# A change to a kernel

A Trainium2 kernel in Tile. Each change is traced through the code before it is run; then its result is given, and at the end why.

## The inputs

From the reference program:

~~~python
D_MODEL = 1024
BATCH = 1
SEQ = 512
DEPTH = 2
HEAD_DIM = 64
A_HEADS = 4
A_KV_HEADS = 2
B_HEADS = 6
C_HEADS = 6
D_MIX = (A_HEADS + B_HEADS + C_HEADS) * HEAD_DIM
D_FF = 2816
GRID_W = 64
ROPE_THETA = 10000.0
Q_BLOCK = 128
DIL_PAIRS = ((128, 1), (512, 4), (2048, 16))
REL_BUCKETS = 32
REL_MAX_DIST = 1024
CONV_K = 5
CHUNK = 64
NORM_EPS = 1e-6
NEG_INF = -1e30
A_QW = A_HEADS * HEAD_DIM
A_KVW = A_KV_HEADS * HEAD_DIM
B_W = B_HEADS * HEAD_DIM
C_W = C_HEADS * HEAD_DIM
IN_SIZES = (A_QW, A_KVW, A_KVW, B_W, B_W, B_W, C_W, C_W, C_W, C_W, 2 * C_HEADS, 2 * C_HEADS)
N_IN = sum(IN_SIZES)
IN_SPLITS = [int(s) for s in np.cumsum(IN_SIZES)[:-1]]
kernel_name = 'hymba_style_hybrid_encoder'
F32 = jnp.float32
_drawn_inputs = setup_inputs
def setup_inputs(seed: int = 0) -> dict:
    key = jax.random.key(seed)
    ks = iter(jax.random.split(key, 40))
    L = DEPTH
    def nrm(shape, scale):
        return jax.random.normal(next(ks), shape, F32) * scale
    def gain(shape):
        return 1.0 + 0.02 * jax.random.normal(next(ks), shape, F32)
    x = nrm((BATCH, SEQ, D_MODEL), 1.0)
    rel_bias = nrm((REL_BUCKETS, B_HEADS), 0.5)
    ffn1_norm = gain((L, D_MODEL))
    ffn1_w_gate = nrm((L, D_MODEL, D_FF), D_MODEL ** -0.5)
    ffn1_w_up = nrm((L, D_MODEL, D_FF), D_MODEL ** -0.5)
    ffn1_w_down = nrm((L, D_FF, D_MODEL), D_FF ** -0.5)
    mix_norm = gain((L, D_MODEL))
    w_in = nrm((L, D_MODEL, N_IN), D_MODEL ** -0.5)
    a_q_norm = gain((L, HEAD_DIM))
    a_k_norm = gain((L, HEAD_DIM))
    b_q_norm = gain((L, HEAD_DIM))
    b_k_norm = gain((L, HEAD_DIM))
    c_conv = nrm((L, CONV_K, 3 * C_W), CONV_K ** -0.5)
    c_A_log = jnp.log(jax.random.uniform(next(ks), (L, 2, C_HEADS), F32, 1.0, 16.0))
    dt = jnp.exp(jax.random.uniform(next(ks), (L, 2, C_HEADS), F32, math.log(1e-3), math.log(1e-1)))
    c_dt_bias = dt + jnp.log(-jnp.expm1(-dt))
    c_out_norm = gain((L, HEAD_DIM))
    w_out = nrm((L, D_MIX, D_MODEL), D_MIX ** -0.5)
    ffn2_norm = gain((L, D_MODEL))
    ffn2_w_gate = nrm((L, D_MODEL, D_FF), D_MODEL ** -0.5)
    ffn2_w_up = nrm((L, D_MODEL, D_FF), D_MODEL ** -0.5)
    ffn2_w_down = nrm((L, D_FF, D_MODEL), D_FF ** -0.5)
    return {'x': x, 'rel_bias': rel_bias,
            'ffn1_norm': ffn1_norm, 'ffn1_w_gate': ffn1_w_gate, 'ffn1_w_up': ffn1_w_up, 'ffn1_w_down': ffn1_w_down,
            'mix_norm': mix_norm, 'w_in': w_in,
            'a_q_norm': a_q_norm, 'a_k_norm': a_k_norm, 'b_q_norm': b_q_norm, 'b_k_norm': b_k_norm,
            'c_conv': c_conv, 'c_A_log': c_A_log, 'c_dt_bias': c_dt_bias, 'c_out_norm': c_out_norm,
            'w_out': w_out,
            'ffn2_norm': ffn2_norm, 'ffn2_w_gate': ffn2_w_gate, 'ffn2_w_up': ffn2_w_up, 'ffn2_w_down': ffn2_w_down}
def setup_inputs(seed=0):
    import zlib
    import numpy as np
    out = dict(_drawn_inputs(seed))
    spreads = {}
    factors = {'ffn1_norm': 4.0,
     'mix_norm': 3.01,
     'a_q_norm': 8.0,
     'a_k_norm': 8.0,
     'b_q_norm': 8.0,
     'b_k_norm': 8.0,
     'c_out_norm': 5.896,
     'ffn2_norm': 5.136}
    for name, (base, spread) in spreads.items():
        noise = np.random.default_rng([zlib.crc32(name.encode()), seed]).standard_normal(out[name].shape)
        drawn = base * np.exp(spread * noise) if base else spread * noise
        out[name] = __import__('jax').numpy.asarray(drawn.astype(out[name].dtype))
    for name, factor in factors.items():
        out[name] = (out[name] * factor).astype(out[name].dtype)
    return out
~~~

## The kernel

This version passes the check below. Parts that the changes do not touch are left out, as marked.

~~~python
from contextlib import ExitStack, nullcontext
import math
import numpy as np
import concourse.bass as bass
import concourse.tile as tile
from concourse import mybir
F32 = mybir.dt.float32
F32R = mybir.dt.float32r
BF16 = mybir.dt.bfloat16
I32 = mybir.dt.int32
AF = mybir.ActivationFunctionType
ALU = mybir.AluOpType
AX = mybir.AxisListType.X
PSUM = bass.MemoryType.PSUM
DRAM = bass.MemoryType.DRAM
P = 128
T = 512
D = 1024
FF = 2816
KD = D // P
NT = T // P
NL = 2
# ... lines 23 to 30 stand in the diff
GATES, DECAYS = 5, 5
EPS = 1e-6
NEG = -1e30
NLINE = 2 * T - 1
NWIN = T + 3 * P
CONST_COLS = {}
_off = 0
# ... lines 38 to 57 left out
    same = (m // 64) == (j // 64)
# ... lines 59 to 96 left out
class Body:
# ... lines 98 to 111 left out
    def open_work(self):
        self.work = ExitStack()
        side = {"side": "right", "reuse_waits": "tile"}
# ... lines 115 to 120 left out
    def load_x(self):
        src = self.a["x"] if self.saved is None else self.saved
        self.x_scope = self.tc.tile_pool(name="x", bufs=KD, side="right", reuse_waits="tile")
# ... lines 124 to 151 left out
    def build_lines(self, ps=None):
        nc = self.nc
        self.line = self.dram.tile([6, P * (2 * T + 1)], F32, name="line")
        one = self.dram.tile([6, NLINE], F32, name="oneline")
        with self.tc.tile_pool(name="lines", bufs=1) as lp, (nullcontext(ps) if ps else self.banks("lp")) as ps:
# ... lines 157 to 164 left out
            row = lp.tile([6, NLINE], F32, name="row")
# ... lines 166 to 171 left out
        for h in range(6):
            dst = self.line[h:h + 1, :].rearrange("o (p n) -> (o p) n", n=2 * T + 1)[:, 0:NLINE]
            nc.scalar.dma_start(out=dst, in_=one[h:h + 1, :].to_broadcast([P, NLINE]))
    def weight(self, src, n, tiles=None):
        nc = self.nc
        if tiles is None:
            raw = self.wp.tile([P, n], F32, name="wraw", tag="wraw", bufs=2)
# ... lines 179 to 182 left out
        with self.tc.high_priority():
            nc.sync.dma_start(out=raw, in_=src)
            nc.scalar.activation(out=hi, in_=raw, func=AF.Copy)
            nc.vector.tensor_tensor(out=lo, in0=raw, in1=hi, op=ALU.subtract)
        return hi, lo
    def mm3(self, out, w, x, first, last):
        nc = self.nc
        nc.tensor.matmul(out=out, lhsT=w[0], rhs=x[0], start=first, stop=False)
        nc.tensor.matmul(out=out, lhsT=w[0], rhs=x[1], start=False, stop=False)
        nc.tensor.matmul(out=out, lhsT=w[1], rhs=x[0], start=False, stop=last)
    def rsqrt(self, y, v, t):
# ... lines 194 to 196 left out
        nc.vector.tensor_scalar(out=y.bitcast(I32), in0=t.bitcast(I32), scalar1=-1.0, scalar2=float(0x5F3759DF),
                                op0=ALU.mult, op1=ALU.add)
        for _ in range(3):
            nc.vector.tensor_tensor(out=t, in0=y, in1=y, op=ALU.mult)
            nc.vector.scalar_tensor_tensor(out=t, in0=t, scalar=-0.5, in1=v, op0=ALU.mult, op1=ALU.mult)
            nc.vector.scalar_tensor_tensor(out=y, in0=t, scalar=1.5, in1=y, op0=ALU.add, op1=ALU.mult)
    def norm_add(self, n, i):
# ... lines 204 to 207 left out
        n["hi"] = nc.scalar.activation(out=hi, in_=x, func=AF.Copy, scale=g)
        nc.vector.scalar_tensor_tensor(out=lo, in0=x, scalar=g, in1=hi, op0=ALU.mult, op1=ALU.subtract)
        n["x"].append((hi, lo))
        if i == 0:
            n["acc"] = self.npool.tile([P, T], F32, name="acc")
            nc.gpsimd.tensor_tensor(out=n["acc"], in0=x, in1=x, op=ALU.mult)
        else:
# ... lines 215 to 223 stand in the diff
                                 rhs=self.ones[:, 0:1], start=True, stop=True)
        v = self.npool.tile([P, NT], F32, name="nv")
        t = self.npool.tile([P, NT], F32, name="nt")
# ... lines 227 to 233 stand in the diff
        r = self.npool.tile([P, T], F32, name="rstd")
        nc.vector.tensor_copy(out=r, in_=pr)
        n["rstd"], n["rcol"] = r, col
    def banks(self, name):
        return self.tc.tile_pool(name=name, bufs=4, space=PSUM, reuse_waits="tile")
    def ffn(self, n, wgu, wd, nxt):
        nc, tc = self.nc, self.tc
        scope = lambda name, bufs: tc.tile_pool(name=name, bufs=bufs, reuse_waits="tile")
        with scope("fs", 2) as fs, scope("fh", max(FGROUPS)) as fh, self.banks("fp") as ps:
            f0 = 0
            for gi, ng in enumerate(FGROUPS):
                hs = []
                for f in range(f0, f0 + ng):
                    if self.hold and f == 3:
                        self.build_lines(ps)
                    pp = []
                    for which in range(2):
                        hold = self.tc.issue_after(self.hold) if self.hold and f + which == 1 else nullcontext()
                        with hold:
                            hi, lo = self.weight(wgu[f, :, which], D)
                        p = ps.tile([P, T], F32, name="pg", tag="mm")
                        pp.append(p)
                        for k in range(KD):
                            c = slice(k * P, k * P + P)
                            self.mm3(p, (hi[:, c], lo[:, c]), n["x"][k], k == 0, k == KD - 1)
                        if which == 0:
                            if f == 0:
                                self.norm_end(n, ps)
# ... lines 262 to 266 left out
                    nc.vector.tensor_tensor(out=h, in0=pp[1], in1=s, op=ALU.mult)
                    hh = fh.tile([P, T], F32R, name="hh")
                    hl = fh.tile([P, T], F32R, name="hl")
                    nc.scalar.activation(out=hh, in_=h, func=AF.Copy)
                    nc.vector.tensor_tensor(out=hl, in0=h, in1=hh, op=ALU.subtract)
                    hs.append((hh, hl))
                for dm in range(KD):
                    hi, lo = self.weight(wd[dm, :, f0 * P:(f0 + ng) * P], ng * P)
                    p = ps.tile([P, T], F32, name="pd", tag="mm")
                    for j in range(ng):
                        c = slice(j * P, j * P + P)
                        self.mm3(p, (hi[:, c], lo[:, c]), hs[j], j == 0, j == ng - 1)
                    nc.vector.scalar_tensor_tensor(out=self.x[dm], in0=p, scalar=0.5, in1=self.x[dm],
                                                   op0=ALU.mult, op1=ALU.add)
                    if gi == len(FGROUPS) - 1 and nxt is not None:
# ... lines 282 to 285 left out
    def mixer(self, n, l, sm, nxt):
        def scope(name, **kw):
            return self.tc.tile_pool(name=name, bufs=1, reuse_waits="tile", **kw)
        right = {"side": "right"}
        with scope("mix") as mp:
            m = Mixer(self, n, l, sm, mp)
            aux = scope("aux", space=PSUM)
            m.ps = aux.__enter__()
# ... lines 294 to 332 stand in the diff
                    self.open_work()
                    self.load_x()
                    with scope("outp", space=PSUM, **right) as pp:
                        m.project_out(pp, qkvp, nxt)
class Mixer:
# ... lines 338 to 344 stand in the diff
        hi, lo = w
        p = pp.tile([P, T], F32, name="pc", tag="mm", bufs=self.nmm)
        for kk in range(KD):
            c = slice(kk * rows, kk * rows + rows)
            self.k.mm3(p[0:rows], (hi[:, c], lo[:, c]), self.n["x"][kk], kk == 0, kk == KD - 1)
        return p
    def silu(self, pool, out, half, bufs=2):
        nc = self.nc
        t = pool.tile([P, T], F32, name="tanh", bufs=bufs)
        nc.scalar.activation(out=t, in_=half, func=AF.Tanh)
        nc.vector.scalar_tensor_tensor(out=out, in0=t, scalar=1.0, in1=half, op0=ALU.add, op1=ALU.mult)
    def conv(self, pp, pool, ct):
        k, nc, n = self.k, self.nc, self.n
        p = self.columns(pp, k.weight(k.a["w_c"][self.l, ct], D), P)
        xb = pool.tile([P, T + 4], F32, name="xb", bufs=2)
# ... lines 360 to 362 left out
        y = pool.tile([P, T], F32, name="cs", bufs=9)
        taps = self.sm["conv"] if ct < 6 else self.half
        w = lambda j: taps[:, ct * 5 + j:ct * 5 + j + 1]
        nc.scalar.activation(out=y, in_=xb[:, 0:T], func=AF.Copy, scale=w(0))
        for j in range(1, 5):
            nc.vector.scalar_tensor_tensor(out=y, in0=xb[:, j:j + T], scalar=w(j), in1=y, op0=ALU.mult, op1=ALU.add)
        if ct < 6:
            nc.scalar.activation(out=y, in_=y, func=AF.Silu)
        else:
            self.silu(pool, y, y)
        return y
# ... lines 374 to 380 stand in the diff
        nc.vector.tensor_tensor(out=ab, in0=p[0:24], in1=n["rstd"][0:24], op=ALU.mult)
        self.ab = ab
        pss = pp.tile([P, T], F32, name="pss")
        cs = []
        for ct in range(6):
            y = self.conv(pp, pool, ct)
            cs.append(y)
            sq = pool.tile([P, T], F32, name="sqc", bufs=2)
            nc.scalar.activation(out=sq, in_=y, func=AF.Square)
            for t in range(NT):
                for r in (0, 64):
                    nc.tensor.matmul(out=pss[r:r + 64, t * 12 + 2 * ct:t * 12 + 2 * ct + 2],
                                     lhsT=sq[:, t * P + r:t * P + r + 64], rhs=c["heads"], start=True, stop=True)
# ... lines 394 to 400 left out
        cs = [self.conv(pp, pool, ct) for ct in range(6, 9)]
        self.delta_values(cs)
    def project_z(self, pp, pool):
        k, nc, n = self.k, self.nc, self.n
        self.z = self.mp.tile([P, 3, T], F32, name="z")
        for j in range(3):
            p = self.columns(pp, k.weight(k.a["w_c"][self.l, 9 + j], D), P)
# ... lines 408 to 410 left out
    def delta_gates(self, pool):
        nc, mp, c, sm = self.nc, self.mp, self.c, self.sm
        ident = c["ident"]
        pt = self.aux("pabt")
# ... lines 415 to 422 left out
        sh = [P, m, 6]
        both = [P, 2, NT, 6]
# ... lines 425 to 466 left out
        self.step = mp.tile([P, 2, 8, 6], F32, name="step")
        self.lstep = mp.tile([P, 8, 2, 3], F32, name="lstep")
# ... lines 469 to 476 left out
    def delta_keys(self, pool, cs, pss):
        nc, mp, c, k = self.nc, self.mp, self.c, self.k
        self.kq = [mp.tile([P, 2, 8, 64], F32, name=f"kq{p}") for p in range(3)]
        ssq = pool.tile([P, NT, 12], F32, name="ssq")
        wide = pool.tile([P, NT, 32], F32, name="rq")
        nc.gpsimd.memset(wide, 0.0)
        rq = wide[:, :, 0:12]
        tmp = pool.tile([P, NT, 12], F32, name="rt")
        nc.vector.tensor_scalar(out=ssq, in0=pss[:, 0:48].rearrange("p (t h) -> p t h", h=12), scalar1=EPS, scalar2=None,
                                op0=ALU.add)
        k.rsqrt(rq, ssq, tmp)
        nc.vector.tensor_scalar(out=rq[:, :, 0:6], in0=rq[:, :, 0:6], scalar1=0.125, scalar2=None, op0=ALU.mult)
        rows = self.aux("prq")
        for t in range(NT):
            nc.tensor.transpose(out=rows[0:32, t * P:t * P + P], in_=wide[:, t], identity=c["ident"])
        both = pool.tile([64, T], F32R, name="rqr")
        nc.scalar.activation(out=both[0:32], in_=rows[0:32], func=AF.Copy)
        nc.vector.tensor_tensor(out=both[32:64], in0=rows[0:32], in1=both[0:32], op=ALU.subtract)
        chunks = lambda ap: ap.rearrange("p (c i) -> p c i", i=64)
        for a in range(2):
            for pr in range(3):
                ct = 3 * (1 - a) + pr
                p = self.aux("pR")
                nc.tensor.matmul(out=p, lhsT=k.pick[:, ct * P:ct * P + P], rhs=both, start=True, stop=True)
                nc.vector.tensor_tensor(out=self.kq[pr][:, a], in0=chunks(p), in1=chunks(cs[ct]), op=ALU.mult)
    def delta_updates(self, pool):
        nc, c = self.nc, self.c
        self.kd = [self.mp.tile([P, NT, 384], F32, name=f"kd{d}") for d in range(2)]
        hd = lambda ap: ap.rearrange("p (h d) -> p h d", d=64)
        for t in range(NT):
            p = self.aux("pt")
            for pr in range(3):
                nc.tensor.transpose(out=p[:, pr * P:pr * P + P], in_=self.kq[pr][:, 0, 2 * t:2 * t + 2].rearrange("p c i -> p (c i)"), identity=c["ident"])
            for d in range(2):
                tau = t if d == 0 else 3 - t
                nc.vector.tensor_tensor(out=hd(self.kd[d][:, t]), in0=hd(p[:, 0:384]),
                                        in1=self.ek[:, d, tau].unsqueeze(2).to_broadcast([P, 6, 64]), op=ALU.mult)
    def delta_values(self, cs):
        nc = self.nc
        self.vs = self.mp.tile([P, 8, 384], F32, name="vs")
        for t in range(NT):
            p = self.aux("pt")
            for pr in range(3):
                nc.tensor.transpose(out=p[:, pr * P:pr * P + P], in_=cs[pr][:, t * P:t * P + P], identity=self.c["ident"])
# ... lines 521 to 528 stand in the diff
        self.dec = []
        for t in range(NT):
            for d in range(2):
                sfx = "_f" if d == 0 else "_r"
                tau = t if d == 0 else 3 - t
                gt = dec.tile(sh, F32, name="gt", bufs=2)
                nc.gpsimd.tensor_tensor(out=gt, in0=self.g[:, d, tau].unsqueeze(2).to_broadcast(sh),
                                        in1=c["tri64" + sfx].unsqueeze(1).to_broadcast(sh), op=ALU.mult)
                pe = self.aux("pe")
# ... lines 538 to 540 left out
                nc.tensor.matmul(out=pv, lhsT=k.ident16, rhs=k.mask16[:, d].unsqueeze(1).to_broadcast(sh),
                                 start=False, stop=True)
                de = dec.tile(sh, F32, name="de", bufs=8)
                nc.scalar.activation(out=de, in_=pv, func=AF.Exp)
                db = dec.tile(sh, F32, name="db", bufs=8)
                nc.gpsimd.tensor_tensor(out=db, in0=de, in1=self.nbeta[:, d, tau].unsqueeze(2).to_broadcast(sh),
                                        op=ALU.mult)
                self.dec.append((de, db))
    def delta_systems(self):
        nc, mp = self.nc, self.mp
        self.Y = [mp.tile([P, NT, 6, 64], F32, name=f"Y{d}") for d in range(2)]
        self.A = [mp.tile([P, NT, 6, 64], F32, name=f"A{d}") for d in range(2)]
        for t in range(NT):
            for par in range(2):
                pgq = self.aux("pgq")
                hb = slice(64 * par, 64 * par + 64)
                for pr in range(3):
                    for hf in range(2):
                        kq = self.kq[pr]
                        nc.tensor.matmul(out=pgq[64 * hf:64 * hf + 64, pr * P:pr * P + P],
                                         lhsT=kq[hb, 0, 2 * t + hf], rhs=kq[hb, :, 2 * t + hf],
                                         start=True, stop=True)
                pv = pgq[:, 0:384].rearrange("p (h a i) -> p h a i", a=2, i=64)
                for d in range(2):
                    de, db = self.dec[2 * t + d]
                    nc.vector.tensor_tensor(out=self.Y[d][:, t, par::2], in0=pv[:, :, 0], in1=db[:, par::2], op=ALU.mult)
                    nc.vector.tensor_tensor(out=self.A[d][:, t, par::2], in0=pv[:, :, 1], in1=de[:, par::2], op=ALU.mult)
    def delta_solve(self, pool):
        nc, k = self.nc, self.k
        dma = nc.sync
        nb = NT * 6
        n96 = 4 * nb
        X = pool.tile([P, nb, 32], F32, name="X")
        block = lambda y, b: y[32 * b:32 * b + 32].rearrange("p t h i -> p (t h) i")[:, :, 32 * (b % 2):32 * (b % 2) + 32]
        fm = "b s j i -> (b s) j i"
# ... lines 576 to 590 stand in the diff
            shp = [n96, 2, na, nz]
# ... lines 592 to 610 stand in the diff
        parts = []
        for hf in range(2):
            for d in range(2):
                a, b = 64 * hf + 32 * d, 64 * hf + 32 * (1 - d)
                parts.append((self.Y[d], slice(a, a + 32), slice(b, b + 32), slice(32 * (1 - d), 32 * (1 - d) + 32)))
        turns = [(q, divmod(q, 6)) for q in range(12)]
        for tp in range(2):
            p1 = self.aux("pp1")
            for q, (t, h) in turns:
                t += 2 * tp
                for y, ra, rb, cols in parts:
                    nc.tensor.matmul(out=p1[rb, q * 32:q * 32 + 32], lhsT=y[ra, t, h, cols], rhs=X[ra, t * 6 + h],
                                     start=True, stop=True)
            ps = pool.tile([P, 384], F32, name="p1s")
            nc.scalar.activation(out=ps, in_=p1[:, 0:384], func=AF.Copy)
            p2 = self.aux("pp2")
            for q, (t, h) in turns:
                t += 2 * tp
                for y, ra, rb, cols in parts:
                    nc.tensor.matmul(out=p2[ra, q * 32:q * 32 + 32], lhsT=ps[rb, q * 32:q * 32 + 32],
                                     rhs=y[rb, t, h, cols], start=True, stop=True)
            for y, ra, rb, cols in parts:
                dst = y[ra, 2 * tp:2 * tp + 2].rearrange("p t h i -> p (t h) i")[:, :, cols]
                nc.scalar.activation(out=dst, in_=p2[ra, 0:384].rearrange("p (q i) -> p q i", i=32), func=AF.Copy)
    def delta_scan(self, sp):
# ... lines 636 to 643 stand in the diff
        for s in range(8):
            dirs = []
            for d in range(2):
                ch = s if d == 0 else 7 - s
                t, hf = divmod(ch, 2)
                dirs.append((d, ch, t, slice(64 * hf, 64 * hf + 64)))
            es = self.step[:, 1, s].unsqueeze(2).to_broadcast(sh)
# ... lines 651 to 665 stand in the diff
            for h in range(6):
                for d, ch, t, r in dirs:
                    nc.tensor.matmul(out=pr_[r, h * 64:h * 64 + 64], lhsT=self.Y[d][r, t, h],
                                     rhs=rhs[r, h * 64:h * 64 + 64], start=True, stop=True)
            vn = sp.tile([P, 384], F32, name="vn")
            nc.vector.tensor_tensor(out=hd(vn), in0=hd(pr_[:, 0:384]),
                                    in1=self.step[:, 0, s].unsqueeze(2).to_broadcast(sh), op=ALU.mult)
            if s < 7:
                pS = two("pS")
                for d, ch, t, r in dirs:
                    for h in range(6):
                        pr, par = divmod(h, 2)
# ... lines 678 to 690 stand in the diff
                    nc.tensor.matmul(out=po[r, h * 64:h * 64 + 64], lhsT=self.A[d][r, t, h],
                                     rhs=vn[r, h * 64:h * 64 + 64], start=True, stop=True)
            if s < 4:
                for d, ch, t, r in dirs:
                    if s == 0:
                        nc.scalar.activation(out=self.o[r, t], in_=po[r, 0:384], func=AF.Copy)
                    else:
                        nc.vector.tensor_tensor(out=self.o[r, t], in0=po[r, 0:384], in1=t2[r], op=ALU.add)
            else:
                nc.vector.tensor_tensor(out=t2, in0=po[:, 0:384], in1=t2, op=ALU.add)
                for d, ch, t, r in dirs:
                    nc.gpsimd.tensor_tensor(out=self.o[r, t], in0=self.o[r, t], in1=t2[r], op=ALU.add)
            yield
    def project_groups(self, pp_pool, mp, pool):
        k, nc, n, c = self.k, self.nc, self.n, self.c
        self.qkv = []
        gain = pool.tile([P, 384], F32, name="aqk")
        nc.scalar.dma_start(out=gain, in_=k.a["aqk"][self.l])
        self.ssq = mp.tile([P, 3, NT, 4], F32, name="ssqb")
# ... lines 710 to 718 stand in the diff
                    wc = slice(j * w, j * w + w)
                    xh, xl = n["x"][kk]
                    for t in range(NT):
                        tk = slice(t * P, t * P + P)
                        o = pp[t][:, 0:w]
                        nc.tensor.matmul(out=o, lhsT=xh[:, tk], rhs=hi[:, wc], start=kk == 0, stop=False)
                        nc.tensor.matmul(out=o, lhsT=xh[:, tk], rhs=lo[:, wc], start=False, stop=False)
# ... lines 726 to 743 stand in the diff
        nc.vector.tensor_scalar(out=self.nbk, in0=self.sm["bk"], scalar1=-1.0, scalar2=None, op0=ALU.mult)
    def scales(self, pool, name, ssq, shape):
        nc = self.nc
        rq, tmp = (pool.tile(shape, F32, name=f"r{x}{name}") for x in "qt")
# ... lines 748 to 759 stand in the diff
        for t in range(NT):
            qf = qkv[:, t, 0:384]
            q3 = qf.rearrange("p (h d) -> p h d", d=64)
            nc.vector.tensor_tensor(out=q3, in0=q3, in1=rq[:, t].unsqueeze(2).to_broadcast([P, 6, 64]), op=ALU.mult)
            nc.vector.tensor_tensor(out=qf, in0=qf, in1=gain, op=ALU.mult)
            cs = c["cos"][:, t * 64:t * 64 + 64].unsqueeze(1)
            sn = c["sin"][:, t * 64:t * 64 + 64].unsqueeze(1)
            rt = pool.tile([P, 6, 64], F32, name="rope")
            for hf in range(2):
                o = slice(32 * hf, 32 * hf + 32)
                i = slice(32 - 32 * hf, 64 - 32 * hf)
                nc.vector.tensor_tensor(out=rt[:, :, o], in0=q3[:, :, i], in1=sn[:, :, o].to_broadcast([P, 6, 32]),
                                        op=ALU.mult)
            nc.vector.tensor_tensor(out=q3, in0=q3, in1=cs.to_broadcast([P, 6, 64]), op=ALU.mult)
            nc.vector.tensor_tensor(out=q3, in0=q3, in1=rt, op=ALU.add)
    low, high = slice(0, 64), slice(64, 128)
    def open_keys(self, pool):
# ... lines 777 to 779 left out
        self.homes.append(pool)
        self.pads.append(kl)
    def turned(self, p, qkv, tl):
        for t in range(NT):
            self.nc.tensor.transpose(out=p[:, t * P:t * P + P], in_=qkv[:, t, tl * P:tl * P + P], identity=self.c["ident"])
        return p
    def queries(self, home, p, g):
        nc, low, high = self.nc, self.low, self.high
        gain = lambda r: g if isinstance(g, float) else g[r]
        out = []
        for hb, other in ((low, high), (high, low)):
            q = home.tile([P, T], F32R, name="qs", tag="qs", bufs=2)
            nc.scalar.activation(out=q[hb], in_=p[hb], func=AF.Copy, scale=gain(hb))
            nc.vector.scalar_tensor_tensor(out=q[other], in0=p[hb], scalar=gain(hb), in1=q[hb],
                                           op0=ALU.mult, op1=ALU.subtract)
            out.append(q)
        return out
    def keys(self, which, p, g):
        nc, low, high = self.nc, self.low, self.high
        gain = lambda r: g if isinstance(g, float) else g[r]
        kh, kl = self.homes[which].tile([P, 2, T], F32R, name="kh", tag="kh"), self.pads[which]
        for i, hb in enumerate((low, high)):
            for r in (low, high):
                nc.scalar.activation(out=kh[r, i], in_=p[hb], func=AF.Copy, scale=gain(r))
# ... lines 804 to 814 stand in the diff
        self.mix, self.exps = [None] * KD, []
        low, high = self.low, self.high
        ops = {0: self.first}
        def load(i):
            bank = lambda: pp.tile([P, T], F32, name="pqk", tag="t", bufs=2)
            home = self.homes[i % 2]
            if i == 1:
                ops[i] = (self.queries(home, self.turned(bank(), self.qkv[0], i), 0.125), *ops[0][1:])
            elif i < 5:
                g = self.qkv[i - 1]
                ops[i] = (self.queries(home, self.turned(bank(), g, 0), self.gq8),
                          self.keys((i - 1) % 2, self.turned(bank(), g, 1), self.nbk), g[:, :, 256:384])
        state = {}
        def scores(tile_, t):
            ps = [pp.tile([P, T], F32, name="psc", tag="s", bufs=2) for _ in range(2)]
            if t == 0:
                state["pv"] = pp.tile([P, T], F32, name="pav", tag="v")
                state["bias"] = []
                if tile_ >= 2:
                    for h in (2 * tile_ - 4, 2 * tile_ - 3):
                        bias = ap.tile([P, NWIN], F32, name="bias", bufs=BIAS_BUFS)
                        src = k.line[h:h + 1, 0:P * 2 * T].rearrange("o (p n) -> (o p) n", n=2 * T)
                        nc.sync.dma_start(out=bias, in_=src[:, P - 1:P - 1 + NWIN])
                        state["bias"].append(bias)
            if t == LOAD_AT:
                load(tile_ + 1)
            tk = slice(t * P, t * P + P)
            q, (kh, kl), v = ops[tile_]
            for par in range(2):
                nc.tensor.matmul(out=ps[par], lhsT=q[par][:, tk], rhs=kh[:, par], start=True, stop=False)
                nc.tensor.matmul(out=ps[par], lhsT=q[par][:, tk], rhs=kl[:, par], start=False, stop=True)
            probs = []
            for par in range(2):
                pb = ap.tile([P, T], F32, name="prob", bufs=2 * AHEAD + 2)
                row = ap.tile([P, 2], F32, name="row", bufs=2 * AHEAD + 2)
# ... lines 850 to 855 left out
                    nc.vector.tensor_tensor_reduce(out=pb, in0=ps[par], in1=state["bias"][par][:, o:o + T], scale=1.0,
                                                   scalar=3e38, op0=ALU.add, op1=ALU.min, accum_out=nm)
# ... lines 858 to 883 left out
        for unit in range(5 * NT):
# ... lines 885 to 890 left out
    def delta_finish(self, sp):
        k, nc, c = self.k, self.nc, self.c
        sh = [P, 6, 64]
        hd = lambda ap: ap.rearrange("p (h d) -> p h d", d=64)
        ssq = sp.tile([P, NT, 6], F32, name="ossq")
        rq = sp.tile([P, NT, 6], F32, name="orq")
        tmp = sp.tile([P, NT, 6], F32, name="ort")
        for ts in ((1, 3), (0, 4, 3)):
            ts = slice(*ts)
            for t in range(NT)[ts]:
                sq = sp.tile([P, 384], F32, name="t1")
# ... lines 902 to 909 left out
        for pr in range(3):
# ... lines 911 to 920 left out
    def project_out(self, pp, qkvp, nxt):
        k, nc = self.k, self.nc
        for dm in range(KD):
            spare = None
            if dm < 1:
                spare = (qkvp.tile([P, D], F32, name=f"woraw{dm}", tag="qkv1"),
# ... lines 927 to 990 left out
    for nm, src in (("ffn1", "ffn1_norm"), ("mix", "mix_norm"), ("ffn2", "ffn2_norm")):
        put(nm, z[src].reshape(NL, KD, P).transpose(0, 2, 1))
    put("conv", z["c_conv"].reshape(NL, 5, 9, P).transpose(0, 3, 2, 1).reshape(NL, P, 45))
    for nm, src in (("bq", "b_q_norm"), ("bk", "b_k_norm"), ("og", "c_out_norm")):
# ... lines 995 to 1015 left out
~~~

## The check

Each version is built for the chip and then run in the instruction-level simulator with its race detector on. The run must end, and the outputs must be finite and agree with the reference within bounds. A version can fail by a data race, a semaphore race, a deadlock, NaN or inf, wrong values, a read of memory that it has not written, or a refusal by the build. The simulator fills memory that was never written with NaN and refuses most reads of bytes that still belong to an earlier tile. Tile gives a tile its slot at its first write; tiles of one tag take their slots in the order in which the code first writes them, while other ready work may be reordered; a deadlock over slots is found when the kernel is built. The race detector takes semaphore waits and drains, with what follows from them, as order. Queue order serves between TensorE's matmuls and transposes, except in the row-tile case below; on another engine it does not order a compute instruction's write after an earlier compute instruction's read, whatever the distance. It also counts as data races, when nothing orders them, two engines on one PSUM bank and 32-partition quadrant, reads included; two matmuls from different row tiles of one tiling mode into one bank and quadrant; and two Pool instructions in which different Q7 cores both read or both write the same 16 partitions, the cores being counted from each operand's start partition. A wait on an engine's compute instruction covers its earlier compute instructions. Most reads of SBUF or PSUM bytes last written under another tensor's name are refused, padding included.

## Change 1, to the kernel above

~~~diff
--- before.py
+++ after.py
@@ -23,8 +23,8 @@
 FGROUPS = [8, 7, 7]
 AHEAD = 1
 HOLD = 5
-SCAN_AT = (2, 4, 5, 7, 8, 10, 11, 13)
-FINISH_AT = 14
+SCAN_AT = (1, 3, 4, 6, 7, 9, 10, 12)
+FINISH_AT = 13
 LOAD_AT = 2
 BIAS_BUFS = 4
 OUT_ORDER = [0, 1, 2, 3, 5, 6, 7, 4]
@@ -215,9 +215,9 @@
             sq = self.npool.tile([P, T], F32, name="sq", tag="sq", bufs=2)
             nc.scalar.activation(out=sq, in_=x, func=AF.Square)
             nc.gpsimd.tensor_tensor(out=n["acc"], in0=n["acc"], in1=sq, op=ALU.add)
-    def norm_end(self, n, ps):
-        nc = self.nc
-        pb = ps.tile([P, T], F32, name="pssq", tag="aux", bufs=3)
+    def norm_end(self, n, ps, nb=3):
+        nc = self.nc
+        pb = ps.tile([P, T], F32, name="pssq", tag="aux", bufs=nb)
         for t in range(NT):
             for r in (0, 64):
                 nc.tensor.matmul(out=pb[r:r + 64, t:t + 1], lhsT=n["acc"][:, t * P + r:t * P + r + 64],
@@ -227,7 +227,7 @@
         col = self.npool.tile([P, NT], F32, name="rcol")
         nc.vector.tensor_scalar(out=v, in0=pb[:, 0:NT], scalar1=1.0 / D, scalar2=EPS, op0=ALU.mult, op1=ALU.add)
         self.rsqrt(col, v, t)
-        pr = ps.tile([P, T], F32, name="prow", tag="aux", bufs=3)
+        pr = ps.tile([P, T], F32, name="prow", tag="aux", bufs=nb)
         for t in range(NT):
             nc.tensor.matmul(out=pr[:, t * P:t * P + P], lhsT=col[:, t:t + 1].to_broadcast([P, P]), rhs=self.c["ident"],
                              start=True, stop=True)
@@ -294,39 +294,44 @@
             with scope("conv") as pool:
                 with scope("mmc", space=PSUM, **right) as pp, scope("dec", **right) as dec:
                     m.project_c(pp, pool, dec)
+            aux.__exit__(None, None, None)
             with scope("qkv") as qkvp:
                 first = scope("first")
                 m.homes, m.pads = [], []
                 m.open_keys(first.__enter__())
                 solve = scope("solve")
                 pool = solve.__enter__()
+                aux = scope("join", space=PSUM)
+                m.ps, m.nb = aux.__enter__(), 3
                 m.delta_solve(pool)
-                m.nmm = 4
+                m.nmm = 5
                 with scope("mm", space=PSUM, **right) as pp, scope("gsc", **right) as gsc:
                     m.project_z(pp, gsc)
-                    with scope("pf", space=PSUM, **right) as pf:
-                        m.project_groups(pp, qkvp, gsc)
-                        m.first_pair(pf)
+                    m.project_groups(pp, qkvp, gsc)
                 self.close_work()
                 attn, attnp = scope("attn", **right), scope("attnp", space=PSUM, **right)
                 ap = attn.__enter__()
+                m.wide = lambda: ap.tile([P, NWIN], F32, name="bias", bufs=BIAS_BUFS)
+                m.solve_end()
                 m.open_keys(ap)
                 units = m.attention(ap, attnp.__enter__())
                 next(units)
                 with self.tc.issue_after(m.exps[-1].ins):
                     m.join_blocks(pool)
-                next(units)
+                m.square_group(0)
+                unit = next(units)
                 solve.__exit__(None, None, None)
                 aux.__exit__(None, None, None)
                 with scope("scanp", space=PSUM) as m.ps:
                     with scope("scan") as sp:
                         scan = m.delta_scan(sp)
-                        m.scale_groups(sp)
-                        for unit in units:
+                        while unit is not None:
                             for _ in range(SCAN_AT.count(unit)):
                                 next(scan)
+                            m.scale_step(sp, unit)
                             if unit == FINISH_AT:
                                 m.delta_finish(sp)
+                            unit = next(units, None)
                     attnp.__exit__(None, None, None)
                     attn.__exit__(None, None, None)
                     first.__exit__(None, None, None)
@@ -338,7 +343,7 @@
     def __init__(self, k, n, l, sm, mp):
         self.k, self.n, self.l, self.sm, self.mp = k, n, l, sm, mp
         self.tc, self.nc, self.c = k.tc, k.nc, k.c
-    nb, nmm = 3, 3
+    nb, nmm = 4, 3
     def aux(self, name):
         return self.ps.tile([P, T], F32, name=name, tag="aux", bufs=self.nb)
     def columns(self, pp, w, rows, last=None):
@@ -374,7 +379,7 @@
     def project_c(self, pp, pool, dec):
         k, nc, n, c = self.k, self.nc, self.n, self.c
         p = self.columns(pp, k.weight(k.a["w_ab"][self.l], KD * 24), 24)
-        k.norm_end(n, self.ps)
+        k.norm_end(n, self.ps, self.nb)
         self.half = pool.tile([P, 45], F32, name="half")
         nc.vector.tensor_scalar(out=self.half, in0=self.sm["conv"], scalar1=0.5, scalar2=None, op0=ALU.mult)
         ab = pool.tile([24, T], F32, name="ab")
@@ -521,8 +526,8 @@
             for hf in range(2):
                 r = slice(64 * hf, 64 * hf + 64)
                 a, b = sorted((2 * t + hf, 7 - 2 * t - hf))
-                nc.scalar.activation(out=self.vs[r, a:b + 1:b - a],
-                                     in_=p[r, 0:384].unsqueeze(1).to_broadcast([64, 2, 384]), func=AF.Copy)
+                self.last_v = nc.scalar.activation(out=self.vs[r, a:b + 1:b - a],
+                                                   in_=p[r, 0:384].unsqueeze(1).to_broadcast([64, 2, 384]), func=AF.Copy)
     def delta_decays(self, dec):
         nc, c, k = self.nc, self.c, self.k
         sh = [P, 6, 64]
@@ -576,15 +581,15 @@
         flip = "p j i -> p i j"
         scratch = [[k.dram.tile([4, nb, 32, 32], F32, name=f"s{i}_{self.l}_{d}") for i in range(3)] for d in range(2)]
         Z = pool.tile([n96, 2, 32, 32], F32, name="Z")
-        spare = self.homes[0]
-        turned = [spare.tile([n96, 32, 32], F32, name="zt0", tag="kh"), pool.tile([n96, 32, 32], F32, name="zt1")]
+        zt = pool.tile([n96, 32, 32], F32, name="zt", tag="zt")
         for d in (1, 0):
             s1 = scratch[d][0]
             for b in range(4):
                 dma.dma_start(out=s1[b].rearrange("s j i -> j s i"), in_=block(self.Y[d], b))
-            dma.dma_start(out=turned[1] if d else Z[:, 0], in_=s1.rearrange(fm))
-        nc.scalar.activation(out=Z[:, 1], in_=turned[1].rearrange(flip), func=AF.Copy)
-        tmp = spare.tile([n96, 2, 256], F32, name="ztmp", tag="qs", bufs=2)
+            dma.dma_start(out=zt if d else Z[:, 0], in_=s1.rearrange(fm))
+        with self.tc.issue_after(self.last_v.ins):
+            nc.scalar.activation(out=Z[:, 1], in_=zt.rearrange(flip), func=AF.Copy)
+        tmp = pool.tile([n96, 2, 256], F32, name="ztmp", tag="zt")
         for r in range(1, 31):
             na, nz = r, 31 - r
             tv = tmp[:, :, 0:na * nz].rearrange("p d (a b) -> p d a b", b=nz)
@@ -592,19 +597,36 @@
             dst = Z[:, :, 0:r, r + 1:32]
             nc.vector.tensor_tensor(out=tv, in0=Z[:, :, 0:r, r:r + 1].to_broadcast(shp),
                                     in1=Z[:, :, r:r + 1, r + 1:32].to_broadcast(shp), op=ALU.mult)
-            last = nc.vector.tensor_tensor(out=dst, in0=dst, in1=tv, op=ALU.add)
-        self.last = [last]
+            nc.vector.tensor_tensor(out=dst, in0=dst, in1=tv, op=ALU.add)
         nc.vector.memset(Z.rearrange("p d j i -> p d (j i)")[:, :, 0:1024:33], 1.0)
+        self.solved = X, Z, scratch, block, fm, flip
+    def solve_end(self):
+        nc = self.nc
+        dma = nc.sync
+        X, Z, scratch, block, fm, flip = self.solved
+        n96 = 4 * NT * 6
+        Yd = lambda d, b: dma.dma_start(out=block(self.Y[d], b), in_=scratch[d][1][b].rearrange("s j i -> j s i"))
+        Xd = lambda d, b: dma.dma_start(out=X[32 * b:32 * b + 32], in_=scratch[d][2][b].rearrange("s j i -> j s i"))
         for d in range(2):
-            nc.scalar.activation(out=turned[d], in_=Z[:, d].rearrange(flip), func=AF.Copy)
-            for z, sd in ((Z[:, d], scratch[d][1 + d]), (turned[d], scratch[d][2 - d])):
-                dma.dma_start(out=sd.rearrange(fm), in_=z)
-        for d in range(2):
-            _, s2, s3 = scratch[d]
-            for b in range(4):
-                dma.dma_start(out=block(self.Y[d], b), in_=s2[b].rearrange("s j i -> j s i"))
-                if b % 2 == d:
-                    dma.dma_start(out=X[32 * b:32 * b + 32], in_=s3[b].rearrange("s j i -> j s i"))
+            dma.dma_start(out=scratch[d][1 + d].rearrange(fm), in_=Z[:, d])
+        for hf in range(2):
+            for d in range(2):
+                half = slice(16 * hf, 16 * hf + 16)
+                zt = self.wide()[0:n96, 0:512].rearrange("p (i j) -> p i j", j=32)
+                src = Z[:, d].rearrange(flip)[:, half]
+                if d == 0:
+                    nc.scalar.activation(out=zt, in_=src, func=AF.Copy)
+                else:
+                    nc.gpsimd.tensor_copy(out=zt, in_=src)
+                dma.dma_start(out=scratch[d][2 - d].rearrange(fm)[:, half], in_=zt)
+        for b in range(4):
+            Yd(0, b)
+        for b in (1, 3):
+            Xd(1, b)
+        for b in range(4):
+            Yd(1, b)
+        for b in (0, 2):
+            Xd(0, b)
         self.X = X
     def join_blocks(self, pool):
         nc, X = self.nc, self.X
@@ -636,8 +658,7 @@
         nc = self.nc
         self.nb = 1
         self.o = sp.tile([P, NT, 384], F32, name="otok")
-        S = sp.tile([P, 2, 3, P], F32, name="S")
-        nc.gpsimd.memset(S, 0.0)
+        S = sp.tile([P, 2, 3, 64], F32, name="S")
         sh = [P, 6, 64]
         hd = lambda ap: ap.rearrange("p (h d) -> p h d", d=64)
         two = lambda name: self.ps.tile([P, 2, T], F32, name=name, tag="two")
@@ -651,15 +672,17 @@
             if s > 0:
                 pkq = two("pkq")
                 for i in range(2):
-                    for d, ch, t, r in dirs:
-                        for pr in range(3):
-                            nc.tensor.matmul(out=pkq[r, i, pr * P:pr * P + P], lhsT=self.kq[pr][:, i, ch], rhs=S[:, d, pr],
-                                             start=True, stop=True)
+                    for h in range(6):
+                        for d, ch, t, r in dirs:
+                            pr, q = h // 2, slice(64 * (h % 2), 64 * (h % 2) + 64)
+                            nc.tensor.matmul(out=pkq[r, i, h * 64:h * 64 + 64], lhsT=self.kq[pr][q, i, ch],
+                                             rhs=S[q, d, pr], start=True, stop=True)
                 rhs = sp.tile([P, 384], F32, name="t1")
                 nc.vector.tensor_tensor(out=hd(rhs), in0=hd(pkq[:, 0, 0:384]), in1=es, op=ALU.mult)
-                nc.vector.tensor_tensor(out=rhs, in0=self.vs[:, s], in1=rhs, op=ALU.subtract)
+                made = nc.vector.tensor_tensor(out=rhs, in0=self.vs[:, s], in1=rhs, op=ALU.subtract)
                 t2 = sp.tile([P, 384], F32, name="t2")
-                nc.vector.tensor_tensor(out=hd(t2), in0=hd(pkq[:, 1, 0:384]), in1=es, op=ALU.mult)
+                with self.tc.issue_after(made.ins):
+                    nc.vector.tensor_tensor(out=hd(t2), in0=hd(pkq[:, 1, 0:384]), in1=es, op=ALU.mult)
             else:
                 rhs = self.vs[:, 0]
             pr_ = self.aux("prr")
@@ -678,13 +701,13 @@
                         nc.tensor.matmul(out=pS[64 * par:64 * par + 64, d, pr * 64:pr * 64 + 64],
                                          lhsT=self.kd[d][r, t, h * 64:h * 64 + 64], rhs=vn[r, h * 64:h * 64 + 64],
                                          start=True, stop=True)
-                for par in range(2):
-                    q = slice(64 * par, 64 * par + 64)
-                    ns = S[q, :, :, 64 * par:64 * par + 64]
-                    nc.gpsimd.tensor_tensor(out=ns, in0=ns, in1=self.lstep[q, s].unsqueeze(3).to_broadcast([64, 2, 3, 64]),
+                new = pS[:, :, 0:192].rearrange("p d (h v) -> p d h v", v=64)
+                if s == 0:
+                    nc.vector.tensor_copy(out=S, in_=new)
+                else:
+                    nc.gpsimd.tensor_tensor(out=S, in0=S, in1=self.lstep[:, s].unsqueeze(3).to_broadcast([P, 2, 3, 64]),
                                             op=ALU.mult)
-                    nc.vector.tensor_tensor(out=ns, in0=pS[q, :, 0:192].rearrange("p d (h v) -> p d h v", v=64), in1=ns,
-                                            op=ALU.add)
+                    nc.vector.tensor_tensor(out=S, in0=new, in1=S, op=ALU.add)
             po = self.aux("po")
             for h in range(6):
                 for d, ch, t, r in dirs:
@@ -710,9 +733,11 @@
         ssq = self.ssq
         for gi in range(4):
             nh, w = (6, 512) if gi == 0 else (4, 384)
-            pp = [pp_pool.tile([P, T], F32, name="pgr", tag="mm", bufs=4) for _ in range(NT)]
+            pp = [pp_pool.tile([P, T], F32, name="pgr", tag="mm", bufs=self.nmm) for _ in range(NT)]
             src = k.a["w_ga"][self.l] if gi == 0 else k.a["w_gb"][self.l, gi - 1]
             for ku in range(4):
+                if gi == 3 and ku == 2:
+                    self.first_pair()
                 hi, lo = k.weight(src[ku], 2 * w)
                 for j in range(2):
                     kk = 2 * ku + j
@@ -726,18 +751,20 @@
                         nc.tensor.matmul(out=o, lhsT=xl[:, tk], rhs=hi[:, wc], start=False, stop=kk == KD - 1)
             qkv = mp.tile([P, NT, w], F32, name=f"qkv{gi}")
             for t in range(NT):
-                nc.scalar.activation(out=qkv[:, t], in_=pp[t][:, 0:w], func=AF.Copy, scale=n["rcol"][:, t:t + 1])
+                if gi == 3 and t % 2:
+                    nc.vector.tensor_scalar(out=qkv[:, t], in0=pp[t][:, 0:w], scalar1=n["rcol"][:, t:t + 1], scalar2=None,
+                                            op0=ALU.mult)
+                else:
+                    nc.scalar.activation(out=qkv[:, t], in_=pp[t][:, 0:w], func=AF.Copy, scale=n["rcol"][:, t:t + 1])
             self.qkv.append(qkv)
-            wq = nh * 64
-            sums = pool.tile([P, NT, 6], F32, name="ssqa") if gi == 0 else ssq[:, gi - 1]
-            with self.tc.issue_after(self.last[0].ins) if gi else nullcontext():
+            if gi == 0:
+                sums = pool.tile([P, NT, 6], F32, name="ssqa")
                 for t in range(NT):
                     sq = pool.tile([P, 384], F32, name="sqg")
-                    nc.scalar.activation(out=sq[:, 0:wq], in_=qkv[:, t, 0:wq], func=AF.Square)
-                    nc.vector.tensor_reduce(out=sums[:, t], in_=sq[:, 0:wq].rearrange("p (h d) -> p h d", d=64), axis=AX,
-                                            op=ALU.add)
-            if gi == 0:
-                self.rotate(qkv, self.scales(pool, "a", sums, [P, NT, 6]), gain, pool)
+                    nc.scalar.activation(out=sq, in_=qkv[:, t, 0:384], func=AF.Square)
+                    nc.vector.tensor_reduce(out=sums[:, t], in_=sq.rearrange("p (h d) -> p h d", d=64), axis=AX, op=ALU.add)
+                with self.tc.high_priority():
+                    self.rotate(qkv, self.scales(pool, "a", sums, [P, NT, 6]), gain, pool)
         self.gq8 = self.mp.tile([P, 1], F32, name="gq8")
         nc.vector.tensor_scalar(out=self.gq8, in0=self.sm["bq"], scalar1=0.125, scalar2=None, op0=ALU.mult)
         self.nbk = self.mp.tile([P, 1], F32, name="nbk")
@@ -748,12 +775,24 @@
         nc.vector.tensor_scalar(out=ssq, in0=ssq, scalar1=1.0 / 64, scalar2=EPS, op0=ALU.mult, op1=ALU.add)
         self.k.rsqrt(rq, ssq, tmp)
         return rq
-    def scale_groups(self, pool):
-        rq = self.scales(pool, "b", self.ssq, [P, 3, NT, 4])
-        for g in range(3):
-            for t in range(NT):
+    def square_group(self, g):
+        nc = self.nc
+        for t in (0, 2):
+            sq = self.wide()[:, 0:512]
+            nc.scalar.activation(out=sq.rearrange("p (t c) -> p t c", c=256), in_=self.qkv[1 + g][:, t:t + 2, 0:256],
+                                 func=AF.Square)
+            nc.vector.tensor_reduce(out=self.ssq[:, g, t:t + 2].rearrange("p t h -> p (t h)"),
+                                    in_=sq.rearrange("p (h d) -> p h d", d=64), axis=AX, op=ALU.add)
+    def scale_step(self, pool, unit):
+        if unit in (1, 2):
+            self.square_group(unit)
+        if unit == 2:
+            self.rq = self.scales(pool, "b", self.ssq, [P, 3, NT, 4])
+        g, t = divmod(2 * unit - 6, 4) if unit < 5 else (1 + (unit - 5) // 4, (unit - 5) % 4)
+        for t in ((t, t + 1) if unit < 5 else (t,)):
+            if unit > 2 and g < 3:
                 q3 = self.qkv[1 + g][:, t, 0:256].rearrange("p (h d) -> p h d", d=64)
-                self.nc.gpsimd.tensor_tensor(out=q3, in0=q3, in1=rq[:, g, t].unsqueeze(2).to_broadcast([P, 4, 64]),
+                self.nc.gpsimd.tensor_tensor(out=q3, in0=q3, in1=self.rq[:, g, t].unsqueeze(2).to_broadcast([P, 4, 64]),
                                              op=ALU.mult)
     def rotate(self, qkv, rq, gain, pool):
         nc, c = self.nc, self.c
@@ -804,11 +843,11 @@
             nc.vector.scalar_tensor_tensor(out=kl[hb, i], in0=p[hb], scalar=gain(hb), in1=kh[hb, i],
                                            op0=ALU.mult, op1=ALU.subtract)
         return kh, kl
-    def first_pair(self, pool):
-        bank = lambda: pool.tile([P, T], F32, name="pfirst")
+    def first_pair(self):
         qkv = self.qkv[0]
-        kv = self.keys(0, self.turned(bank(), qkv, 2), 1.0), qkv[:, :, 384:512]
-        self.first = (self.queries(self.homes[0], self.turned(bank(), qkv, 0), 0.125), *kv)
+        with self.tc.high_priority():
+            kv = self.keys(0, self.turned(self.aux("pfirst"), qkv, 2), 1.0), qkv[:, :, 384:512]
+            self.first = (self.queries(self.homes[0], self.turned(self.aux("pfirst"), qkv, 0), 0.125), *kv)
     def attention(self, ap, pp):
         k, nc, c = self.k, self.nc, self.c
         ident = c["ident"]
~~~

### Trace

1. The hunks in order.
- `SCAN_AT` and `FINISH_AT` each move one unit earlier.
- `norm_end` takes `nb` for tag "aux". `nb` becomes 4 during `project_c`.
- `mixer`: "aux" closes early, a PSUM pool "join" opens with `nb` 3, `nmm` becomes 5, and "pf" goes. New calls are `m.wide` (tag "bias"), `solve_end`, `square_group` and `scale_step`.
- `delta_values` records `last_v`.
- `delta_solve`: `zt` and `ztmp` share tag "zt" in "solve". The tail moves to `solve_end`, with half transposes through `wide()` tiles.
- `delta_scan`: `S` shrinks to [P, 2, 3, 64] and loses its memset. The `pkq` matmuls take 64-partition operands `q`. The update of `S` covers 128 partitions.
- `project_groups`: `first_pair` is called at `gi == 3, ku == 2`, some evacuations move to VectorE, and squares remain for `gi == 0` only.
- `scale_groups` becomes `square_group` plus `scale_step`.
- `first_pair` draws its banks from `self.aux`.

2. PSUM banks, limit 8.
- `project_c` held aux 3, "mm" 3 and `pss` 1, which is 7. It now holds 4 + 3 + 1 = 8.
- `project_z` and `project_groups` held aux 3 and mm 4, and `project_groups` also pf 1. They now hold join 3 + mm 5 = 8. Both `columns` and `pgr` use `bufs=self.nmm`, so the tag has one count.
- In attention, "attnp" shows t 2, s 2 and v 1, which is 5, plus join 3 = 8. Lines 858 to 883 are left out and may hold further tiles.
- `ffn` calls `norm_end(n, ps)` and keeps 3. Each printed total reaches 8 at most.

3. Tag "zt", one slot. Can it deadlock? `zt` is written by the d = 1 DMA and read once by `activation(out=Z[:, 1], in_=zt...)`. `tmp` is first written at r = 1 by a multiply that reads `Z[:, :, ...]`, so it already follows that copy. The slot passes on without a cycle. The largest `na * nz` is 15 × 16 = 240, inside 256.

4. `solve_end`.
- The old code sent `Z[:, d]` to `scratch[d][1 + d]` and the flipped copy to `scratch[d][2 - d]`. The new code has the same targets.
- The flipped copy goes in two halves of 16 rows: `src` is [96, 16, 32] = 512 columns, inside `NWIN` = 896, and lands in `[:, half]`.
- `Xd(1, b)` for b in (1, 3) and `Xd(0, b)` for b in (0, 2) match the old `b % 2 == d`.
- The GpSimd copy reads `Z[:, 1]` and writes SBUF, both starting at partition 0. It touches no PSUM, and each Q7 core stays on its own 16 partitions.
- The four `wide()` tiles fill the 4 "bias" slots, and each is freed by its own DMA. The squares come later in code order.

5. `first_pair` at `gi == 3, ku == 2`. It reads `self.qkv[0]`, appended and rotated at `gi == 0`. Four `pgr` accumulations are open in "mm", while the transposes write "join" tiles, which are other banks, so no written-bits are cleared under an open group.

6. `scale_step`, taking units as yielded 0, 1, 2 and so on (lines 885 to 890 are left out).
- `square_group(0)` comes first, unit 1 squares group 1, and unit 2 squares group 2 and forms `rq`.
- Unit 3: `divmod(0, 4)` scales g 0, t 0 and 1. Unit 4: `divmod(2, 4)` scales g 0, t 2 and 3.
- Units 5 to 8 scale g 1, units 9 to 12 scale g 2, and unit 13 gives g = 3, which is skipped.
- With `LOAD_AT = 2`, `load(2)` reads `qkv[1]` near unit 6, `load(3)` reads `qkv[2]` near unit 10, and `load(4)` reads `qkv[3]` near unit 14.
- With `AHEAD = 1` these may come one unit earlier: 5, 9 and 13, against scaling finished after units 4, 8 and 12. That is still in order, with no margin to spare. The exact offset sits in the omitted lines.

7. `S` without the memset. At s = 0, `tensor_copy(out=S, in_=new)` writes all of `S`. `new` is `pS[:, :, 0:192]`, written for both `par`, both `d` and pr 0 to 2. The first read of `S` is at s = 1, so nothing unwritten is read. The old `S` was block-diagonal, so contracting over partitions `q` alone gives the same sums.

8. The new `pkq` matmuls. Do two row tiles now write one bank and quadrant? `pkq` is [P, 2, T] fp32, so index `i` selects one 2 KiB bank. The output is `pkq[r, i, h * 64:h * 64 + 64]`, and the operands `self.kq[pr][q, i, ch]` and `S[q, d, pr]` start at partition `64 * (h % 2)`. The Trainium skill, "TensorE: Matmul & The Clock Gate", takes the row tile from where the operands start in SBUF and the column tile from the output's start partition.

First trip, s = 1. For d = 0, ch = 1 and r = 64:128. For d = 1, ch = 6 and r = 0:64. With i = 0:
- h 0, d 0: row tile 0, output partitions 64:128, columns 0:64.
- h 0, d 1: row tile 0, output partitions 0:64, columns 0:64.
- h 1, d 0: row tile 64, output partitions 64:128, columns 64:128.
- h 1, d 1: row tile 64, output partitions 0:64, columns 64:128.

The first and third matmuls write bank i = 0, quadrants 2 and 3, from row tiles 0 and 64, both as 64 × 64 tiles. The second and fourth do the same in quadrants 0 and 1. The pattern repeats for h 2 to 5, for i = 1, at s = 4 (ch 4 and 3) and at s = 7 (ch 7 and 0).

9. What orders them? No wait stands between these matmuls. All of them read `S` and `kq`, so their inputs are ready together. Their columns are disjoint and all lie in the one tile `pkq`, where TensorE pairs get queue order only. The check does not accept queue order across row tiles of one tiling mode in one bank and quadrant. The Trainium skill, "PSUM — Partial Sum Buffer", says different row tiles may not access one bank at the same time and records the collision for one bank and quadrant.

The old loop used all 128 partitions, a single row tile. The neighbouring matmuls keep row tiles apart by construction:
- `pr_` and `po` use `r` for both operands and output, so each row tile has its own quadrants.
- `pS` has row tile `r`, set by `d`, and bank `d`.
- `pgq` takes a fresh tile for each `par`.

The new loop alone mixes row tiles in a bank and quadrant, which is a counted race.

10. Weighing. Steps 2 to 5 and 7 close. Step 6 holds on the printed indices, and a slip there could show as wrong values at the end. The SBUF total cannot be formed, though "solve" does not grow and `S` halves. The conflict of steps 8 and 9 arises on every schedule, at scan step s = 1 of layer 0. The forecast is that the build succeeds and the race detector then reports a PSUM bank conflict on `pkq`.

Verdict before the run: it fails with a data race (chance of passing: 6 in 100).

### Result

The version failed with a data race.

~~~text
PsumBankConflict: PSUM bank conflict (core 0): PE WRITE(pkq_4741) and the earlier PE WRITE(pkq_4741) both use PSUM bank 1, partitions 64-95, and nothing orders them: the earlier instruction is PE instruction #2766 and engine PE is only synchronized with PE instructions through #2745. PSUM collision: two Tensor Engine matmuls from different row tiles (stationary operands at SBUF partitions 0 and 64, tiling mode 64x64) write the same PSUM bank quadrant (partitions 64-127 and 64-127) without ordering. The PE array runs different row tiles of one tiling mode concurrently; on trn2 this is NRT error 1004 (PSUM_COLLISION) at 4 or more fp32 columns per matmul and silently wrong sums at 1-2 columns.
Prior Instruction I-4742 :  PE Matmult wait:S[DVE_49]>=515 out=[dt.float32@pkq_4741_set+65536:[[1024, 64], [1, 64]]] in=[dt.float32@S_4579_set:[[384, 64], [1, 64]], dt.float32@kq0_3123_set+64:[[1024, 64], [1, 64]]] start_tensor_calc=True stop_tensor_calc=True tile_size=(64, 64) tile_position=(0, 64) 
Current Instruction I-4744 :  PE Matmult out=[dt.float32@pkq_4741_set+65600:[[1024, 64], [1, 64]]] in=[dt.float32@S_4579_set+24576:[[384, 64], [1, 64]], dt.float32@kq0_3123_set+65600:[[1024, 64], [1, 64]]] start_tensor_calc=True stop_tensor_calc=True tile_size=(64, 64) tile_position=(64, 64) 
~~~

## Trying a fix

Steps 8 and 9 found this: `I-4742` at `tile_position=(0, 64)` is `h` 0 and `I-4744` at `(64, 64)` is `h` 1, both for `d` 0, writing bank 1, partitions 64-127, of `pkq`. Indexing the bank by `h % 2` gives each row tile its own.

~~~diff
--- before.py
+++ after.py
@@ -669,5 +669,6 @@
                 t, hf = divmod(ch, 2)
                 dirs.append((d, ch, t, slice(64 * hf, 64 * hf + 64)))
-            es = self.step[:, 1, s].unsqueeze(2).to_broadcast(sh)
+            es = self.step[:, 1, s].rearrange("p (m a) -> p m a", a=2).unsqueeze(3).to_broadcast([P, 3, 2, 64])
+            pairs = lambda ap: ap.rearrange("p (m a v) -> p m a v", a=2, v=64)
             if s > 0:
                 pkq = two("pkq")
@@ -676,12 +677,14 @@
                         for d, ch, t, r in dirs:
                             pr, q = h // 2, slice(64 * (h % 2), 64 * (h % 2) + 64)
-                            nc.tensor.matmul(out=pkq[r, i, h * 64:h * 64 + 64], lhsT=self.kq[pr][q, i, ch],
+                            o = i * 192 + pr * 64
+                            nc.tensor.matmul(out=pkq[r, h % 2, o:o + 64], lhsT=self.kq[pr][q, i, ch],
                                              rhs=S[q, d, pr], start=True, stop=True)
                 rhs = sp.tile([P, 384], F32, name="t1")
-                nc.vector.tensor_tensor(out=hd(rhs), in0=hd(pkq[:, 0, 0:384]), in1=es, op=ALU.mult)
+                part = lambda i: pkq[:, :, i * 192:i * 192 + 192].rearrange("p a (m v) -> p m a v", v=64)
+                nc.vector.tensor_tensor(out=pairs(rhs), in0=part(0), in1=es, op=ALU.mult)
                 made = nc.vector.tensor_tensor(out=rhs, in0=self.vs[:, s], in1=rhs, op=ALU.subtract)
                 t2 = sp.tile([P, 384], F32, name="t2")
                 with self.tc.issue_after(made.ins):
-                    nc.vector.tensor_tensor(out=hd(t2), in0=hd(pkq[:, 1, 0:384]), in1=es, op=ALU.mult)
+                    nc.vector.tensor_tensor(out=pairs(t2), in0=part(1), in1=es, op=ALU.mult)
             else:
                 rhs = self.vs[:, 0]
~~~

Each bank now takes one row tile, and the two directions still use separate quadrants. Both banks hold 2 × 192 = 384 columns, and the views restore head order 2m + a. Both VectorE reads now wait for all 24 matmuls. A hidden risk remains on Pool: the full-height `S` and `scale_step` multiplies and the additions into `self.o` starting at partition 64 use different Q7 cores, perhaps without a wait between them. Chance of passing: 57 in 100.

The patched version passed the check.

The run confirms that a bank per row tile removes the conflict on `pkq` in the simulator; the patched version was not run on a chip. The patch cures the fault without an added wait between TensorE instructions. It gives up one overlap: the read for `rhs` needed the bank of `i` = 0 alone, and now follows the `i` = 1 matmuls too. The Pool risk in the forecast did not show as a race in this run.

## Why change 1 failed

The rule that decides is in the message and in the Trainium skill, "PSUM — Partial Sum Buffer": two matmuls from different row tiles of one tiling mode that write one PSUM bank and 32-partition quadrant have to be ordered, and software has to see to it. Before the change, `lhsT=self.kq[pr][:, i, ch]` and `rhs=S[:, d, pr]` spanned all 128 partitions, so these matmuls shared a single row tile and queue order served. By the message, a trn2 chip would give error 1004 at 4 or more columns, and these matmuls write 64 (not run).

The trace in hindsight. Steps 8 and 9 decided it: the pair that they list first for s = 1, i = 0 is the pair that the detector reported.

The successful build settles the PSUM totals of step 2, the "zt" slot of step 3 and the SBUF total that step 10 could not form. Step 6 rested on left-out lines for the unit numbering, and step 2 for the rest of "attnp". The patched version keeps `scale_step`, `solve_end` and `S` without its memset, and it passed, so the check found no fault in the parts that steps 4, 6 and 7 trace.

To carry over. When a change cuts a matmul's operands from 128 partitions to slices with different start partitions, list row tile, PSUM bank and output quadrants for each matmul of the loop. Two row tiles of one tiling mode that write one bank and quadrant need separate banks, separate quadrants (as in `pr_` and `po`), or a wait or an explicit drain between them, even at disjoint columns.
